# Transformer block: two attention branches, gated merge, SwiGLU feed-forward, final norm

A Trainium2 kernel in Tile, and a series of changes to it. Each change is traced through the code, then its result is given.

The kernel walks a flat list of matmul steps, each using two 128-row weight tiles; weights arrive by DMA into `raw` tiles and `split` cuts them into a float32r high and low part up to `AHEAD` steps early. TensorE accumulates three of the four high/low products in PSUM tiles of tag `acc`, while transposes use tag `tp`; with four slots each they take all eight 2 KiB banks that the Trainium skill's page "PSUM — Partial Sum Buffer" gives. Most activations live in 33 slots of tag `T`, one 4 KiB row per partition each. Follow-up work on ScalarE, VectorE and TensorE is queued by `later` and `at` for a given step and is issued ahead of that step's matmuls; the framework derives all waits from the tiles that are read and written. From `w_out` on, pairs of 512-column slabs are multiplied together, and in every pair but `wo0` and `gu0` one region of two k-chunks uses seven block products in place of eight.

## The inputs

The reference program's inputs, by name, type and shape:

~~~text
x: float32 [1, 256, 2048]
positions: int32 [1, 256]
attn_norm: float32 [1, 2048]
w_in: float32 [1, 2048, 8000]
q_norm: float32 [1, 512]
w_uq: float32 [1, 512, 1536]
kv_norm: float32 [1, 256]
w_ukv: float32 [1, 256, 2048]
w_branch_a: float32 [1, 1024, 2048]
w_branch_b: float32 [1, 1024, 2048]
w_out: float32 [1, 2048, 2048]
ffn_norm: float32 [1, 2048]
w_gate: float32 [1, 2048, 5632]
w_up: float32 [1, 2048, 5632]
w_down: float32 [1, 5632, 2048]
final_norm: float32 [2048]
~~~

## The kernel

This version passes the check below.

~~~python
import math
from contextlib import ExitStack
import numpy as np
import concourse.bass as bass
import concourse.tile as tile
from concourse import mybir
from concourse._compat import with_exitstack
from concourse.masks import make_identity
F32 = mybir.dt.float32
F32R = mybir.dt.float32r
I32 = mybir.dt.int32
AF = mybir.ActivationFunctionType
OP = mybir.AluOpType
P = 128
NT = 2
S = NT * P
D = 2048
DFF = 5632
HEADS = 8
QR, KVR, ROPE = 512, 256, 64
THETA = 500000.0
EPS = 1e-6
BIG = -3.0e38
SC_A = 128 ** -0.5
SC_B = 192 ** -0.5
CQ0 = 3 * 1024
CKV0 = CQ0 + QR
GA0 = CKV0 + KVR + ROPE
GB0 = GA0 + D
RAWS = 4
AHEAD = 3
START = 8
TAIL = 4
TSLOTS = 33
RAWS2 = 2
PLAIN = "a00 b00 a02 b02 a10 b10 a12 b12 a20 b20 a22 b22 a30 a32 b30 b32"
BETWEEN = "1 a20 5 2 a22 3 6 a30 4 7 a32 b20 b22 b30 b32"
DOWN = "a00 a02 a10 a12 a20 a22 1 a50 5 2 a52 3 6 a60 4 7 a62 b00 b02 b10 b12 b20 b22 b50 b52 b60 b62"
def _inv2pi_parts():
    from fractions import Fraction
    digits = "0.15915494309189533576888376337251436203445964574045644874766734405889679763422653509"
    r = Fraction(digits)
    parts = []
    for _ in range(5):
        e = math.floor(math.log2(float(abs(r))))
        q = Fraction(2) ** (e - 10)
        c = q * (r // q)
        parts.append(float(c))
        r -= c
    return parts
@with_exitstack
def block_kernel(ctx: ExitStack, tc, x, positions, attn_norm, w_in, q_norm, w_uq, kv_norm, w_ukv,
                 w_branch_a, w_branch_b, w_out, ffn_norm, w_gate, w_up, w_down, final_norm,
                 inv_freq, out):
    nc = tc.nc
    ctx.enter_context(tc.manual_schedule())
    consts = ctx.enter_context(tc.tile_pool(name="consts", bufs=1))
    rawp = ctx.enter_context(tc.tile_pool(name="raw", bufs=RAWS))
    splitp = ctx.enter_context(tc.tile_pool(name="split", bufs=AHEAD + 1))
    tpool = ctx.enter_context(tc.tile_pool(name="big", bufs=TSLOTS))
    attn_ctx = ctx.enter_context(ExitStack())
    work = attn_ctx.enter_context(tc.tile_pool(name="work", bufs=2))
    psum = ctx.enter_context(tc.tile_pool(name="psum", bufs=4, space=bass.MemoryType.PSUM))
    def const(shape, name, dt=F32):
        return consts.tile(shape, dt, name=name)
    def acon(shape, name, dt=F32):
        return work.tile(shape, dt, name=name, tag=name, bufs=1)
    def big(shape, name, dt=F32):
        assert int(np.prod(shape[1:])) == 1024
        return tpool.tile(shape, dt, name=name, tag="T")
    def tps(shape, name, tag="tp"):
        return psum.tile(shape, F32, name=name, tag=tag)
    f32 = lambda ap: ap.bitcast(F32)
    grow = [big([P, 1024], f"grow{i}")[:, :P] for i in range(2)]
    for g in grow:
        nc.vector.memset(g, 0.0)
    xt = [big([P, NT, 512], f"x{c}") for c in range(4)]
    def load_x(c0, n, eng):
        eng.dma_start(xt[c0 // 512][:, :, c0 % 512:c0 % 512 + n],
                      x[:, c0:c0 + n].rearrange("(t p) n -> p t n", p=P))
    load_x(0, 256, nc.scalar)
    warm = const([P, 1], "warm")
    nc.vector.memset(warm, 1.0)
    nc.scalar.activation(warm, warm, AF.Sqrt)
    ident = const([P, P], "ident")
    make_identity(nc, ident)
    posi = const([P, NT], "posi", I32)
    invf = const([P, 32], "invf")
    gcol = {"attn": 0, "q": 0, "kv": 4, "ffn": 6}
    def load_gain(key, g):
        n = g.shape[0] // P
        nc.sync.dma_start(grow[key != "attn"][gcol[key]:gcol[key] + n, :], g.rearrange("(k p) -> k p", p=P))
    load_gain("attn", attn_norm)
    mask = acon([P, 3, P], "mask")
    nc.gpsimd.memset(mask, 0.0)
    for j in (0, 2):
        nc.gpsimd.affine_select(out=mask[:, j, :], in_=mask[:, j, :], pattern=[[-1, P]],
                                compare_op=OP.is_ge, fill=BIG, base=0, channel_multiplier=1)
    maskf = mask.rearrange("p a b -> p (a b)")
    gT = {}
    def gains(i):
        g = gT[i] = const([P, P], f"gT{i}")
        gps = tps([P, P], f"gps{i}")
        nc.tensor.transpose(gps, grow[i], ident)
        nc.vector.tensor_copy(g, gps)
    def gain(key, k):
        return gT[key != "attn"][:, gcol[key] + k: gcol[key] + k + 1]
    L = {}
    def rstd(ss, n, name, apart=False):
        v, r, t = [const([P, NT], name + x) for x in ("_v", "", "_t")]
        def root():
            nc.vector.tensor_reduce(out=v, in_=ss, axis=mybir.AxisListType.X, op=OP.add)
            nc.vector.tensor_scalar(v, v, 1.0 / n, EPS, op0=OP.mult, op1=OP.add)
            if apart:
                later(1, lambda: nc.scalar.activation(t, v, AF.Sqrt))
            else:
                nc.scalar.activation(t, v, AF.Sqrt)
        def invert():
            nc.vector.reciprocal(r, t)
            nc.vector.tensor_mul(t, r, r)
            nc.vector.tensor_mul(t, t, v)
            nc.vector.tensor_scalar(t, t, -0.5, 1.5, op0=OP.mult, op1=OP.add)
            nc.vector.tensor_mul(r, r, t)
        L[name[5:] + "_v"] = v
        return r, root, invert
    junk = const([P, 512], "junk", mybir.dt.bfloat16)
    def sumsq(src, acc):
        nc.scalar.activation(junk[:, :src.shape[-1]], src, AF.Square, accum_out=acc)
    def split_out(src, hi, lo, scale=None):
        if scale is None:
            nc.scalar.copy(hi, src)
            nc.vector.tensor_sub(lo, src, f32(hi))
        else:
            nc.scalar.mul(hi, src, scale)
            nc.vector.scalar_tensor_tensor(lo, src, scale, f32(hi), op0=OP.mult, op1=OP.subtract)
    def transpose4(nat, hi, lo, name, key=None, k0=0, nk=4, j0=0, first=False):
        for j in range(j0, nk, 2):
            tp = tps([P, 2, S], f"{name}_tp{j}")
            for k in range(2):
                for t in range(NT):
                    nc.tensor.transpose(tp[:, k, t * P:(t + 1) * P],
                                        nat[:, t, (j + k) * P:(j + k + 1) * P], ident)
            if key is None:
                split_out(tp, hi[:, j:j + 2, :], lo[:, j:j + 2, :])
            else:
                gk = [gain(key, k0 + j + k) for k in range(2)]
                for k in range(2):
                    if first:
                        nc.vector.tensor_scalar(hi[:, j + k, :], tp[:, k, :], gk[k], None, op0=OP.mult)
                    else:
                        nc.scalar.mul(hi[:, j + k, :], tp[:, k, :], gk[k])
                for k in range(2):
                    nc.vector.scalar_tensor_tensor(lo[:, j + k, :], tp[:, k, :], gk[k], f32(hi[:, j + k, :]),
                                                   op0=OP.mult, op1=OP.subtract)
    def spread(d, nat, hi, lo, name, key=None, k0=0):
        for i in range(2):
            later(d + i, lambda i=i: transpose4(nat, hi, lo, name, key, k0, 2 * i + 2, 2 * i))
    def turned(nat, F, name, j, key=None, k0=0, tag="tp"):
        tp = tps([P, 2, S], f"{name}_tp{j}", tag)
        for k in range(2):
            for t in range(NT):
                nc.tensor.transpose(tp[:, k, t * P:(t + 1) * P], nat[:, t, (j + k) * P:(j + k + 1) * P], ident)
        if key is None:
            nc.scalar.copy(F[:, j:j + 2, :], tp)
        else:
            for k in range(2):
                nc.scalar.mul(F[:, j + k, :], tp[:, k, :], gain(key, k0 + j + k))
    def cut(F, name):
        hi, lo = [big([P, 4, S], name + x, F32R) for x in "hl"]
        nc.scalar.copy(hi, F)
        nc.vector.tensor_sub(lo, F, f32(hi))
        return hi, lo
    def row_sums(F0, F1, name):
        q = [big([P, 2, 4, P], f"{name}q{i}") for i in range(2)]
        o = [[big([P, 2, 4, P], f"{name}q{i}{x}", F32R) for x in "hl"] for i in range(2)]
        a11, a12, a21, a22 = F0[:, :, 0:P], F1[:, :, 0:P], F0[:, :, P:S], F1[:, :, P:S]
        v = nc.vector
        def add():
            v.tensor_add(q[0][:, 0], a21, a22)
            v.tensor_sub(q[0][:, 1], q[0][:, 0], a11)
            v.tensor_sub(q[1][:, 0], a11, a21)
            v.tensor_sub(q[1][:, 1], a12, q[0][:, 1])
        def finish():
            for i in range(2):
                nc.scalar.copy(o[i][0], q[i])
                v.tensor_sub(o[i][1], q[i], f32(o[i][0]))
        return o, add, finish
    def rope(o1, o2, x1, x2, c, s, shape, name):
        ts = [work.tile(shape, F32, name=f"{name}_{i}", tag=f"rope{i}", bufs=1) for i in range(4)]
        nc.vector.tensor_mul(ts[0], x1, c)
        nc.vector.tensor_mul(ts[1], x2, s)
        nc.vector.tensor_mul(ts[2], x2, c)
        nc.vector.tensor_mul(ts[3], x1, s)
        nc.vector.tensor_sub(o1, ts[0], ts[1])
        nc.vector.tensor_add(o2, ts[2], ts[3])
    rt = {}
    def rope_tables():
        v = nc.vector
        sh = [P, NT, 32]
        c = _inv2pi_parts()
        posf = const([P, NT], "posf")
        a, ah, al = const(sh, "ang"), const(sh, "angh", F32R), const(sh, "angl")
        scr = big([P, 1024], "turns")
        scr_i = big([P, 1024], "turns_i", I32)
        f = scr[:, 0:320].rearrange("p (i t f) -> p i t f", i=5, t=NT)
        fl = scr[:, 0:320].rearrange("p (i r) -> p i r", i=5)
        n_f, n_i = scr[:, 320:640], scr_i[:, 0:320]
        acc, tf = scr[:, 640:704], scr[:, 640:768]
        ti, tn = scr_i[:, 320:448], scr[:, 768:896]
        ahf = f32(ah)
        sc = const([P, 2, NT, 32], "sincos")
        sa = const([P, 2, NT, 16], "sincos_a")
        rt["sin"], rt["cos"] = sc[:, 0], sc[:, 1]
        rt["sin_a"], rt["cos_a"] = sa[:, 0], sa[:, 1]
        def angles():
            v.tensor_copy(posf, posi)
            for t in range(NT):
                v.tensor_scalar(a[:, t, :], invf, posf[:, t:t + 1], None, op0=OP.mult)
            v.tensor_copy(ah, a)
            v.tensor_sub(al, a, ahf)
        def products():
            for i, (src, j) in enumerate([(ahf, 0), (ahf, 1), (ahf, 2), (al, 0), (al, 1)]):
                v.tensor_scalar(f[:, i], src, c[j], None, op0=OP.mult)
            v.tensor_copy(n_i, scr[:, 0:320])
            v.tensor_copy(n_f, n_i)
            v.tensor_sub(scr[:, 0:320], scr[:, 0:320], n_f)
        def sums():
            v.tensor_add(acc, fl[:, 2], fl[:, 4])
            for src, j in ((ahf, 3), (ahf, 4), (al, 2), (al, 3)):
                v.scalar_tensor_tensor(acc, src.rearrange("p t f -> p (t f)"), c[j], acc, op0=OP.mult, op1=OP.add)
            for i in (1, 3, 0):
                v.tensor_add(acc, acc, fl[:, i])
        def wrap():
            v.tensor_scalar(scr[:, 704:768], acc, 0.25, None, op0=OP.add)
            v.tensor_copy(ti, tf)
            v.tensor_copy(tn, ti)
            v.tensor_sub(tf, tf, tn)
        def fold():
            for op, back in ((OP.is_gt, OP.subtract), (OP.is_lt, OP.add)):
                v.tensor_scalar(tn, tf, 0.5 if op == OP.is_gt else -0.5, None, op0=op)
                v.tensor_tensor(tf, tf, tn, op=back)
            v.tensor_scalar(tf, tf, 0.49999997, -0.49999997, op0=OP.min, op1=OP.max)
        def sines():
            nc.scalar.activation(sc.rearrange("p a t f -> p (a t f)"), tf, AF.Sin, scale=2.0 * math.pi)
            for i in range(2):
                v.tensor_copy(sa[:, i], sc[:, i].rearrange("p t (f two) -> p t f two", two=2)[:, :, :, 0])
        return [angles, products, sums, wrap, fold, sines]
    jobs = []
    def job(w, kt, lhs, done, name):
        jobs.append(dict(w=w, kt=kt, n=w.shape[1], lhs=lhs, done=done, name=name))
    def pair(w, kt, ops, begin, name, region, order):
        jobs.append(dict(w=w, kt=kt, ops=ops, begin=begin, name=name, region=region, order=order))
    later_q = {}
    now = [0]
    def later(d, fn):
        later_q.setdefault(now[0] + d, []).append(fn)
    def lhs_of(tiles_hi, tiles_lo):
        return lambda kt, t: (tiles_hi[kt // 4][:, kt % 4, t * P:(t + 1) * P],
                              tiles_lo[kt // 4][:, kt % 4, t * P:(t + 1) * P])
    ssx = const([P, NT, 4], "ssx")
    xh = [big([P, 4, S], f"xh{c}", F32R) for c in range(4)]
    xl = [big([P, 4, S], f"xl{c}", F32R) for c in range(4)]
    R = {}
    def x_piece(i):
        c, j = divmod(i, 2)
        transpose4(xt[c], xh[c], xl[c], f"xT{c}", "attn", 4 * c, 2 * j + 2, 2 * j, first=i == 0)
    def x_squares(c):
        for t in range(NT):
            sumsq(xt[c][:, t, :], ssx[:, t, c:c + 1])
    xlhs = lhs_of(xh, xl)
    win = lambda c0, n: w_in[:, c0:c0 + n]
    def scaled(ps, nat, r, eng="v"):
        for t in range(NT):
            if eng == "v":
                nc.vector.tensor_scalar(nat[:, t], ps[t], r[:, t:t + 1], None, op0=OP.mult)
            else:
                nc.scalar.mul(nat[:, t], ps[t], r[:, t:t + 1])
    R["x"], x_root, x_invert = rstd(ssx, D, "rstd_x")
    ssq, sskv = const([P, NT, 1], "ss_q"), const([P, NT, 1], "ss_kv")
    R["q"], q_root, q_invert = rstd(ssq, QR, "rstd_q")
    R["kv"], kv_root, kv_invert = rstd(sskv, KVR, "rstd_kv")
    def cq_done(ps):
        nat = big([P, NT, 512], "cq")
        L["cqh"], L["cql"] = [big([P, 4, S], n, F32R) for n in ("cqh", "cql")]
        def leave():
            scaled(ps, nat, R["x"])
            for t in range(NT):
                sumsq(nat[:, t, :], ssq[:, t])
        later(3, leave)
        spread(6, nat, L["cqh"], L["cql"], "cqT", "q")
        later(6, q_root)
        later(8, q_invert)
    def ckv_done(ps):
        nat = big([P, NT, 512], "ckv")
        scaled(ps, nat[:, :, :KVR + ROPE], R["x"])
        for t in range(NT):
            sumsq(nat[:, t, :KVR], sskv[:, t])
        ckv = L["ckv"] = big([P, 2, 2, S], "ckvT", F32R)
        krn = const([P, NT, ROPE], "krn")
        krs = big([P, 2, NT, 2, 2, ROPE], "krs", F32R)[:, 0]
        kr = L["kr"] = big([P, 2, 2, S], "krT", F32R)[:, 0]
        a = nat[:, :, KVR:KVR + ROPE]
        def rotate():
            rope(krn[:, :, 0:32], krn[:, :, 32:64], a[:, :, 0:32], a[:, :, 32:64], rt["cos"], rt["sin"],
                 [P, NT, 32], "krope")
            for i in range(2):
                nc.scalar.copy(krs[:, :, 0, i, :], krn)
            for i in range(2):
                nc.vector.tensor_sub(krs[:, :, 1, i, :], krn, f32(krs[:, :, 0, 0, :]))
        def turn():
            tp = tps([P, 2, S], "kr_tp")
            for l in range(2):
                for t in range(NT):
                    nc.tensor.transpose(tp[:, l, t * P:(t + 1) * P],
                                        f32(krs[:, t, l]).rearrange("p i d -> p (i d)"), ident)
            nc.scalar.copy(kr, tp)
        later(1, kv_root)
        later(2, lambda: transpose4(nat, ckv[:, 0], ckv[:, 1], "ckvT", "kv", nk=2))
        later(3, kv_invert)
        later(6, rotate)
        later(8, turn)
    gates = {}
    def gate_done(key, c):
        def done(ps):
            nat = gates[key, c] = big([P, NT, 512], f"g{key}{c}")
            scaled(ps, nat, R["x"])
        return done
    def sigmoid(key, c):
        g = gates[key, c]
        nc.scalar.activation(g, g, AF.Sigmoid)
    yT = {}
    PT = [acon([P, 2, 512], f"PT{i}", F32R) for i in range(2)]
    for p in PT:
        nc.gpsimd.memset(f32(p[:, :, 0:P]), 0.0)
    def attention(branch, h, passes, v_of, scale, d1=3, d2=2):
        st = {}
        def stage_s():
            ps = tps([P, NT, S], f"s{branch}{h}")
            for t in range(NT):
                mm = passes(t)
                for i, (l, r) in enumerate(mm):
                    nc.tensor.matmul(ps[:, t, :], lhsT=l, rhs=r, start=i == 0, stop=i == len(mm) - 1)
            s = work.tile([P, 384], F32, name=f"sm{branch}{h}", tag="s")
            mx = work.tile([P, NT], F32, name=f"mx{branch}{h}", tag="mx")
            rs = work.tile([P, NT], F32, name=f"rs{branch}{h}", tag="rs")
            sl = (slice(0, P), slice(P, 384))
            nc.vector.tensor_add(s[:, sl[0]], ps[:, 0, :P], maskf[:, sl[0]])
            for t, src, add in ((0, ps[:, 0, P:], s[:, sl[0]]), (1, ps[:, 1, :], maskf[:, sl[1]])):
                nc.vector.tensor_tensor_reduce(out=s[:, sl[t]], in0=src, in1=add, scale=1.0,
                                               scalar=BIG, op0=OP.add, op1=OP.max, accum_out=mx[:, t:t + 1])
            nc.vector.tensor_scalar(mx, mx, -scale, None, op0=OP.mult)
            for t in range(NT):
                nc.scalar.activation(s[:, sl[t]], s[:, sl[t]], AF.Exp, bias=mx[:, t:t + 1], scale=scale,
                                     accum_out=rs[:, t:t + 1])
            nc.vector.reciprocal(rs, rs)
            for t in range(NT):
                nc.vector.tensor_scalar(s[:, sl[t]], s[:, sl[t]], rs[:, t:t + 1], None, op0=OP.mult)
            st["p"] = s
            later(d1, stage_t)
        def stage_t():
            s = st["p"]
            tp = tps([P, 384], f"pT{branch}{h}")
            for i, j in enumerate((2, 0, 1)):
                nc.tensor.transpose(tp[:, i * P:(i + 1) * P], s[:, j * P:(j + 1) * P], ident)
            pt = st["pt"] = PT[h % 2]
            split_out(tp, pt[:, 0, P:512], pt[:, 1, P:512])
            later(d2, stage_y)
        def stage_y():
            yp = tps([P, S], f"y{branch}{h}")
            pt = st["pt"]
            i = 0
            for kt in range(NT):
                vh, vl = v_of(kt)
                r = slice(256, 512) if kt == 0 else slice(0, 256)
                for l, q in ((vh, 0), (vl, 0), (vh, 1)):
                    nc.tensor.matmul(yp, lhsT=l, rhs=pt[:, q, r], start=i == 0, stop=i == 5)
                    i += 1
            yh, yl = yT[branch]
            split_out(yp, yh[h // 4][:, h % 4, :], yl[h // 4][:, h % 4, :])
        stage_s()
    def scores(t, lh, ll, k):
        if t == 0:
            return [(l, k[:, :, 0:P]) for l in (lh, ll)]
        return [(lh, k[:, 0]), (lh, k[:, 1]), (ll, k[:, 0])]
    def new_y(b):
        yT[b] = ([big([P, 4, S], f"y{b}h{i}", F32R) for i in range(2)],
                 [big([P, 4, S], f"y{b}l{i}", F32R) for i in range(2)])
    def uq_done(c):
        def done(ps):
            nat = big([P, NT, 512], f"qn{c}")
            n4 = nat[:, :, :384]
            scaled(ps, n4, R["q"], "a")
            hv = n4.rearrange("p t (h d) -> p t h d", h=2)
            qrn = work.tile([P, NT, 2, ROPE], F32, name=f"qrn{c}", tag="qrn", bufs=1)
            qrs = work.tile([P, NT * 2, 2, ROPE], F32R, name=f"qrs{c}", tag="qrs", bufs=1)
            qn = L["qn", c] = big([P, 2, 2, S], f"qnT{c}", F32R)
            if c % 2 == 0:
                L["qr", c // 2] = big([P, 2, 2, S], f"qrT{c}", F32R)
            qr = L["qr", c // 2][:, c % 2]
            def rotate():
                for t in range(NT):
                    cs = rt["cos"][:, t, None, :].to_broadcast([P, 2, 32])
                    sn = rt["sin"][:, t, None, :].to_broadcast([P, 2, 32])
                    rope(qrn[:, t, :, 0:32], qrn[:, t, :, 32:64], hv[:, t, :, 128:160], hv[:, t, :, 160:192],
                         cs, sn, [P, 2, 32], f"qrope{c}{t}")
                flat = qrn.rearrange("p t h d -> p (t h) d")
                split_out(flat, qrs[:, :, 0], qrs[:, :, 1])
            def nope_T():
                tp = tps([P, 2, S], f"qn_tp{c}")
                for j in range(2):
                    for t in range(NT):
                        nc.tensor.transpose(tp[:, j, t * P:(t + 1) * P], nat[:, t, j * 192:j * 192 + P], ident)
                split_out(tp, qn[:, 0], qn[:, 1])
            def rope_T():
                tp = tps([P, 2, S], f"qr_tp{c}")
                for j in range(2):
                    for t in range(NT):
                        nc.tensor.transpose(tp[:, j, t * P:(t + 1) * P],
                                            f32(qrs[:, 2 * t + j]).rearrange("p l d -> p (l d)"), ident)
                nc.scalar.copy(qr, tp)
            later(2, nope_T)
            later(4, rotate)
            later(6, rope_T)
        return done
    def ukv_done(c):
        def done(ps):
            kn = work.tile([P, NT, 2, P], F32, name=f"kn{c}", tag="kn", bufs=1)
            vt = L["v", c] = big([P, 2, NT, 2 * P], f"v{c}", F32R)
            r = R["kv"]
            for t in range(NT):
                pv = ps[t].rearrange("p (h d) -> p h d", h=2)
                nc.scalar.mul(kn[:, t], pv[:, :, :P], r[:, t:t + 1])
                vv = vt.rearrange("p l t (h d) -> p l t h d", h=2)
                split_out(pv[:, :, P:], vv[:, 0, t], vv[:, 1, t], r[:, t:t + 1])
            kT = L["kn", c] = big([P, 2, 2, S], f"knT{c}", F32R)
            def go():
                tp = tps([P, 2, S], f"kn_tp{c}")
                for j in range(2):
                    for t in range(NT):
                        nc.tensor.transpose(tp[:, j, t * P:(t + 1) * P], kn[:, t, j, :], ident)
                split_out(tp, kT[:, 0], kT[:, 1])
            later(2, go)
            if c == 0:
                new_y("b")
            for j in range(2):
                later(7 + 3 * j, lambda j=j: mla_head(c, j))
        return done
    def mla_head(c, j):
        qn, kn, qr, kr, v = L["qn", c], L["kn", c], L["qr", c // 2][:, c % 2], L["kr"], L["v", c]
        def passes(t):
            q = slice(t * P, (t + 1) * P)
            rope_part = [(qr[:, j, q], kr[:, :, 0:P])] if t == 0 else [(qr[:, j, q], kr[:, l]) for l in range(2)]
            return scores(t, qn[:, 0, j, q], qn[:, 1, j, q], kn[:, :, j]) + rope_part
        attention("b", 2 * c + j, passes,
                  lambda kt: (v[:, 0, kt, j * P:(j + 1) * P], v[:, 1, kt, j * P:(j + 1) * P]), SC_B)
    def qk_done(key, c):
        def done(ps):
            nat = big([P, NT, 512], f"{key}a{c}")
            scaled(ps, nat, R["x"], "a")
            hv = nat.rearrange("p t (h d) -> p t h d", h=4)
            def rotate(t):
                cs = rt["cos_a"][:, t, None, :].to_broadcast([P, 4, 16])
                sn = rt["sin_a"][:, t, None, :].to_broadcast([P, 4, 16])
                rope(hv[:, t, :, 0:16], hv[:, t, :, 16:32], hv[:, t, :, 0:16], hv[:, t, :, 16:32],
                     cs, sn, [P, 4, 16], f"{key}rope{c}{t}")
            if key == "q":
                T = L[key, c] = [big([P, 4, S], f"{key}T{l}{c}", F32R) for l in "hl"]
            else:
                T = L[key, c] = [big([P, 2, 2, S], f"{key}T{i}{c}", F32R) for i in range(2)]
            for t in range(NT):
                later(4 + t, lambda t=t: rotate(t))
            if key == "q":
                spread(7, nat, T[0], T[1], f"{key}T{c}")
            else:
                for i in range(2):
                    later(7 + i, lambda i=i: transpose4(nat[:, :, 256 * i:], T[i][:, 0], T[i][:, 1],
                                                        f"{key}T{c}{i}", nk=2))
        return done
    def v_done(c):
        def done(ps):
            hi, lo = L["va", c] = [big([P, NT, 512], f"va{l}{c}", F32R) for l in "hl"]
            for t in range(NT):
                split_out(ps[t], hi[:, t], lo[:, t], R["x"][:, t:t + 1])
            if c == 0:
                new_y("a")
            for j in range(4):
                later(2 + 4 * j, lambda j=j: moba_head(c, j))
        return done
    def moba_head(c, j):
        (qh, ql), kt, (vh, vl) = L["q", c], L["k", c], L["va", c]
        def passes(t):
            q = slice(t * P, (t + 1) * P)
            return scores(t, qh[:, j, q], ql[:, j, q], kt[j // 2][:, :, j % 2])
        attention("a", 4 * c + j, passes,
                  lambda kt: (vh[:, kt, j * P:(j + 1) * P], vl[:, kt, j * P:(j + 1) * P]), SC_A)
    def wb_done(c):
        def done(ps):
            g = gates["b", c]
            for t in range(NT):
                nc.vector.tensor_mul(g[:, t], ps[t], g[:, t])
        return done
    mF, mop = {}, {}
    hop, hF, aF, aop = {}, {}, {}, {}
    ssh = const([P, NT, 4], "ssh")
    ssf = const([P, NT, 4], "ssf")
    R["h"], h_root, h_invert = rstd(ssh, D, "rstd_h", True)
    R["h0"], h0_root, h0_invert = rstd(ssh[:, :, 0:1], 512, "rstd_h0", True)
    hs = const([P, NT], "hs")
    def wa_done(c):
        def done(ps):
            a, b = gates["a", c], gates["b", c]
            for t in range(NT):
                nc.vector.tensor_mul(a[:, t], ps[t], a[:, t])
            nc.vector.tensor_add(b, a, b)
            mF[c] = big([P, 4, S], f"mF{c}")
            for i in range(2):
                later(2 + i, lambda i=i: turned(b, mF[c], f"mT{c}", 2 * i))
            def ready():
                mop[c] = cut(mF[c], f"m{c}")
                if c == 1:
                    at("wo0", 6, sums)
            def sums():
                mop["s"], add, finish = row_sums(mF[0], mF[1], "m")
                add()
                later(2, finish)
            later(4, ready)
        return done
    def h_leaves(c, ps, keys):
        h = xt[c]
        for t in range(NT):
            nc.vector.tensor_add(h[:, t], ps[keys[t]], h[:, t])
            sumsq(h[:, t], ssh[:, t, c:c + 1])
        d, e = ((6, 3), (4, 2), (2, 2), (3, 2))[c]
        if c == 0:
            later(2, h0_root)
            later(5, h0_invert)
        st = {}
        def rows():
            st["n"] = big([P, NT, 512], f"hr{c}")
            for t in range(NT):
                nc.scalar.mul(st["n"][:, t], h[:, t], R["h0"][:, t:t + 1])
            hF[c] = big([P, 4, S], f"hF{c}")
        def ready():
            hop[c] = cut(hF[c], f"h{c}")
            if c == 3:
                hop["s"], add, finish = row_sums(hF[0], hF[1], "h")
                later(2, add)
                later(4, finish)
        later(d, rows)
        for i in range(2):
            later(d + e + i, lambda i=i: turned(st["n"], hF[c], f"hT{c}", 2 * i, "ffn", 4 * c))
        later(d + e + 2, ready)
        if c == 3:
            later(1, h_root)
            later(4, h_invert)
            def both():
                nc.vector.tensor_mul(hs, L["h0_v"], R["h0"])
                nc.vector.tensor_mul(hs, hs, R["h"])
            later(5, both)
    def alone(jb, A, B):
        ps, pos = jb["accs"], jb["pos"]
        for u, dst, key in (("P1", A[:, 0], "22"), ("P5", B[:, 1], "12"), ("P6", B[:, 0], "22"), ("P7", A[:, 1], "22")):
            later(pos[u], lambda dst=dst, key=key: nc.scalar.copy(dst, ps[key]))
    def to_residual(jb, j, name):
        if jb["region"] is None:
            return
        A, B = big([P, NT, 512], f"{name}A{j}"), big([P, NT, 512], f"{name}B{j}")
        alone(jb, A, B)
        for i, x in enumerate((A, B)):
            later(jb["pos"]["P7"] + 1 + i, lambda i=i, x=x: nc.vector.tensor_add(xt[2 * j + i], xt[2 * j + i], x))
    def wout_begin(j):
        def begin(jb):
            ps, pos = jb["accs"], jb["pos"]
            to_residual(jb, j, "wo")
            later(pos["a"] + 1, lambda: h_leaves(2 * j, ps, ("11", "21")))
            later(pos["b"], lambda: h_leaves(2 * j + 1, ps, ("12", "22")))
        return begin
    def gu_begin(c):
        def begin(jb):
            ps, pos = jb["accs"], jb["pos"]
            seven = jb["region"] is not None
            A = big([P, NT, 512], f"ga{c}")
            if seven:
                B = big([P, NT, 512], f"up{c}")
                alone(jb, A, B)
            def gate():
                for t, k in enumerate(("11", "21")):
                    if seven:
                        nc.vector.tensor_add(A[:, t], ps[k], A[:, t])
                    nc.scalar.activation(A[:, t], A[:, t] if seven else ps[k], AF.Silu, scale=hs[:, t:t + 1])
                for t in range(NT):
                    nc.scalar.mul(A[:, t], A[:, t], hs[:, t:t + 1])
            def up():
                for t, k in enumerate(("12", "22")):
                    if seven:
                        nc.vector.tensor_add(B[:, t], ps[k], B[:, t])
                    nc.vector.tensor_mul(A[:, t], B[:, t] if seven else ps[k], A[:, t])
                aF[c] = big([P, 4, S], f"aF{c}")
            later(pos["a"] + 1, gate)
            later(pos["b"], up)
            for i in range(2):
                later(pos["b"] + 3 + i, lambda i=i: turned(A, aF[c], f"aT{c}", 2 * i))
        return begin
    def load_gfin():
        gf = L["gf"] = [big([P, 2, 512], f"gf{i}") for i in range(2)]
        for i in range(2):
            nc.sync.dma_start(gf[i].rearrange("p a b -> p (a b)"),
                              final_norm[i * 1024:(i + 1) * 1024].partition_broadcast(P))
    vf = const([P, NT], "vf")
    o_dram = out.rearrange("(t p) n -> p t n", p=P)
    def dn_begin(j):
        def begin(jb):
            ps, pos = jb["accs"], jb["pos"]
            to_residual(jb, j, "dn")
            def leave(i):
                h = xt[2 * j + i]
                for t in range(NT):
                    nc.vector.tensor_add(h[:, t], ps[("11", "21", "12", "22")[2 * i + t]], h[:, t])
                    sumsq(h[:, t], ssf[:, t, 2 * j + i:2 * j + i + 1])
                later(3, lambda: nc.vector.tensor_mul(h, h, L["gf"][j][:, i, None, :].to_broadcast([P, NT, 512])))
            if j == 0:
                later(pos["a"], lambda: leave(0))
                later(pos["b"], lambda: leave(1))
        return begin
    def begin_norm():
        nc.vector.tensor_reduce(out=vf, in_=ssf[:, :, 0:2], axis=mybir.AxisListType.X, op=OP.add)
        nc.vector.tensor_scalar(vf, vf, EPS * D, None, op0=OP.add)
        nc.scalar.activation(warm, warm, AF.Sqrt)
    def last_slab(t, ps):
        h, sq = xt[2][:, t], ssf[:, t, 2:3]
        nc.vector.tensor_add(h, ps, h)
        sumsq(h, sq)
        nc.vector.tensor_mul(h, h, L["gf"][1][:, 0])
        nc.vector.tensor_add(vf[:, t:t + 1], vf[:, t:t + 1], sq)
    def last_done(t, ps):
        h, g = xt[3], L["gf"][1][:, 1]
        v, r, u, ss = [const([P, n], f"{x}_f{t}") for x, n in (("v", 1), ("r", 1), ("u", 1), ("ss", 2))]
        for i in range(2):
            sl = slice(256 * i, 256 * i + 256)
            nc.vector.tensor_add(h[:, t, sl], ps[:, sl], h[:, t, sl])
            sumsq(h[:, t, sl], ss[:, i:i + 1])
        nc.vector.tensor_scalar(v, ss[:, 0:1], ss[:, 1:2], vf[:, t:t + 1], op0=OP.add, op1=OP.add)
        nc.scalar.activation(u, v, AF.Sqrt, scale=1.0 / D)
        nc.vector.reciprocal(r, u)
        nc.vector.scalar_tensor_tensor(u, r, v, r, op0=OP.mult, op1=OP.mult)
        nc.vector.tensor_scalar(u, u, -0.5 / D, 1.5, op0=OP.mult, op1=OP.add)
        nc.vector.tensor_mul(r, r, u)
        for c in (0, 1, 3, 2):
            hc = xt[c][:, t]
            if c == 0:
                nc.vector.tensor_scalar(hc, hc, r, None, op0=OP.mult)
            elif c == 3:
                nc.vector.scalar_tensor_tensor(hc, hc, r, g, op0=OP.mult, op1=OP.mult)
            else:
                nc.scalar.mul(hc, hc, r)
            nc.sync.dma_start(o_dram[:, t, c * 512:(c + 1) * 512], hc)
    job(win(CQ0, QR), 16, xlhs, cq_done, "cq")
    def gate_job(key, c):
        job(win((GA0 if key == "a" else GB0) + 512 * c, 512), 16, xlhs, gate_done(key, c), f"g{key}{c}")
    gate_job("b", 0)
    job(win(CKV0, KVR + ROPE), 16, xlhs, ckv_done, "ckv")
    fill = [lambda: gate_job("b", 2), lambda: gate_job("b", 3),
            lambda: job(win(0, 512), 16, xlhs, qk_done("q", 0), "q0"),
            lambda: job(win(1024, 512), 16, xlhs, qk_done("k", 0), "k0")]
    gate_job("b", 1)
    for c in range(4):
        job(w_uq[:, 384 * c:384 * (c + 1)], 4,
            lambda kt, t: (L["cqh"][:, kt, t * P:(t + 1) * P], L["cql"][:, kt, t * P:(t + 1) * P]),
            uq_done(c), f"uq{c}")
        job(w_ukv[:, 512 * c:512 * (c + 1)], 2,
            lambda kt, t: (L["ckv"][:, 0, kt, t * P:(t + 1) * P], L["ckv"][:, 1, kt, t * P:(t + 1) * P]),
            ukv_done(c), f"ukv{c}")
        fill[c]()
    job(win(2048, 512), 16, xlhs, v_done(0), "v0")
    ylhs = lambda b: (lambda kt, t: lhs_of(*yT[b])(kt, t))
    for c in range(4):
        job(w_branch_b[:, 512 * c:512 * (c + 1)], 8, ylhs("b"), wb_done(c), f"wb{c}")
    job(win(512, 512), 16, xlhs, qk_done("q", 1), "q1")
    job(win(1536, 512), 16, xlhs, qk_done("k", 1), "k1")
    job(win(2560, 512), 16, xlhs, v_done(1), "v1")
    for c in range(4):
        gate_job("a", c)
    for c in range(4):
        job(w_branch_a[:, 512 * c:512 * (c + 1)], 8, ylhs("a"), wa_done(c), f"wa{c}")
    slabs = lambda w, j: [w[:, 512 * c:512 * (c + 1)] for c in (2 * j, 2 * j + 1)]
    for j in range(2):
        pair(slabs(w_out, j), 16, mop, wout_begin(j), f"wo{j}", (None, (0, 1))[j], (PLAIN, BETWEEN)[j])
    for c in range(11):
        pair((w_gate[:, 512 * c:512 * (c + 1)], w_up[:, 512 * c:512 * (c + 1)]), 16, hop, gu_begin(c), f"gu{c}",
             (0, 1) if c else None, BETWEEN if c else PLAIN)
    for j in range(2):
        pair(slabs(w_down, j), 44, aop, dn_begin(j), f"dn{j}", (3, 4), DOWN)
    groups, steps = [], []
    def add_group(w, k0, nk):
        groups.append((w, k0, nk))
        return len(groups) - 1
    def add_step(jb, g, off, mm, pre=None, tag=None):
        steps.append(dict(job=jb, g=g, off=off, mm=mm, src=len(steps), pre=pre,
                          read=off == 2 and tag in ("P1", "P5", "P6", "P7")))
        if tag is not None:
            jb.setdefault("pos", {})[tag] = len(steps) - jb["step0"]
    def normal_lhs(jb, k0, t):
        return lambda k: jb["lhs"](k0 + k, t)
    def block(ops, c, k0, t):
        return lambda k: [x[:, k0 + k, t * P:(t + 1) * P] for x in ops[c]]
    def row_sum(ops, i, k0):
        return lambda k: [x[:, i % 2, k0 + k] for x in ops["s"][i // 2]]
    def pair_steps(jb):
        ops, n = jb["ops"], jb["kt"] // 4
        order = jb["order"].split()
        seven_of = jb["region"]
        r0, r1 = seven_of or (0, 0)
        done = max([r1] + [int(u[1]) for u in order if u[0] in "ab"]) + 1
        G = {}
        def get(x, c):
            if (x, c) not in G:
                G[x, c] = add_group(jb["w"][x], 4 * c, 4)
        for u in order:
            for x, c in {"1": ((0, r0), (1, r0)), "2": ((0, r1), (1, r1))}.get(u, (("ab".find(u[0]), int(u[-2:-1] or 0)),)):
                if x >= 0:
                    get(x, c)
        for c in range(done, n):
            get(0, c)
            get(1, c)
        sub = lambda o, x, y: (lambda: nc.vector.tensor_sub(raws[G[o]], raws[G[x]], raws[G[y]]))
        def seven(name, key, src, lhs, *pre):
            for k0, before in zip((0, 2), (*pre, None, None)):
                add_step(jb, G[src], k0, [(key, lhs(k0))], before, name)
        def eight(x, c, k0, tag=None):
            keys = ("11", "21") if x == 0 else ("12", "22")
            add_step(jb, G[x, c], k0, [(keys[t], block(ops, c, k0, t)) for t in range(NT)], None, tag)
        A = lambda c, t: (lambda k0: block(ops, c, k0, t))
        S_ = lambda i: (lambda k0: row_sum(ops, i - 1, k0))
        T1, T2 = sub((1, r0), (1, r0), (0, r0)), sub((1, r0), (1, r1), (1, r0))
        T3, T4 = sub((0, r0), (1, r0), (0, r0)), sub((0, r1), (0, r1), (1, r0))
        products = {"1": ("22", (0, r0), A(r0, 0), T1), "5": ("12", (1, r0), S_(1)), "2": ("11", (0, r1), A(r1, 0), T2),
                    "3": ("12", (1, r1), S_(4), T3), "6": ("22", (1, r0), S_(2), T4), "4": ("21", (0, r1), A(r1, 1)),
                    "7": ("22", (0, r0), S_(3))}
        for u in order:
            if u in products:
                seven("P" + u, *products[u])
            else:
                eight("ab".index(u[0]), int(u[1]), int(u[2]), u[0])
        for c in range(done, n):
            for x, k0 in ((0, 0), (0, 2), (1, 0), (1, 2)) if c == n - 1 else ((0, 0), (1, 0), (0, 2), (1, 2)):
                eight(x, c, k0, "ab"[x])
        jb["pos"]["a"] = max(jb["pos"].get(u, 0) for u in ("a", "P2", "P4", "P7"))
    for jb in jobs:
        jb["step0"] = len(steps)
        if "begin" in jb:
            pair_steps(jb)
            continue
        k0 = 0
        while k0 < jb["kt"]:
            nk = min(2 if len(groups) < 2 else 4, jb["kt"] - k0)
            g = add_group(jb["w"], k0, nk)
            for k in range(k0, k0 + nk, 2):
                add_step(jb, g, k - k0, [(t, normal_lhs(jb, k, t)) for t in range(NT)])
            k0 += nk
    tail = steps[-TAIL:]
    steps[-TAIL:] = [dict(st, mm=st["mm"][t:t + 1]) for t in range(NT) for st in tail]
    step_of = {jb["name"]: jb["step0"] for jb in jobs}
    for s, st in enumerate(steps):
        jb = st["job"]
        for key, _ in st["mm"]:
            jb.setdefault("first", {}).setdefault(key, s)
            jb.setdefault("last", {})[key] = s
    def at(name, d, fn):
        later_q.setdefault(step_of[name] + d, []).append(fn)
    raws, splits, uses = {}, {}, {}
    for s, st in enumerate(steps):
        if st["src"] == s:
            uses[st["g"]] = uses.get(st["g"], 0) + 1
    n_loaded, home = [0], {}
    def load(pool=rawp):
        g = n_loaded[0]
        if g >= len(groups):
            return
        n_loaded[0] += 1
        w, k0, nk = groups[g]
        home[g] = pool
        t = pool.tile([P, 4, 512], F32, name=f"raw{g}", tag="raw")
        v = t[:, :nk, :w.shape[1]]
        nc.sync.dma_start(v, w[k0 * P:(k0 + nk) * P, :].rearrange("(k p) n -> p k n", p=P))
        raws[g] = v
    def split(s):
        if s >= len(steps) or steps[s]["src"] != s:
            return
        st = steps[s]
        g = st["g"]
        if st["pre"]:
            st["pre"]()
        v = raws[g][:, st["off"]:st["off"] + 2, :]
        n = v.shape[-1]
        hi = splitp.tile([P, 2, 512], F32R, name=f"wh{s}", tag="wh")[:, :, :n]
        lo = splitp.tile([P, 2, 512], F32R, name=f"wl{s}", tag="wl")[:, :, :n]
        nc.scalar.copy(hi, v)
        nc.vector.tensor_sub(lo, v, f32(hi))
        splits[s] = (hi, lo)
        uses[g] -= 1
        if uses[g] == 0:
            del raws[g]
            load(home[g])
    load()
    load_x(256, 256, nc.sync)
    load()
    load_x(512, 512, nc.sync)
    load()
    load_x(1024, 512, nc.sync)
    load_x(1536, 512, nc.sync)
    for _ in range(3, RAWS):
        load()
    nc.sync.dma_start(posi, positions.rearrange("(t p) -> p t", p=P), allow_slow_non_contiguous=True)
    nc.sync.dma_start(invf, inv_freq.partition_broadcast(P))
    for key, g in (("q", q_norm), ("kv", kv_norm), ("ffn", ffn_norm)):
        load_gain(key, g)
    gains(0)
    x_piece(0)
    ready = [0]
    def split_until(s):
        while ready[0] <= s:
            split(ready[0])
            ready[0] += 1
    split_until(1)
    for i in range(1, 8):
        at("cq", i - 1, lambda i=i: x_piece(i))
    at("cq", 7, lambda: gains(1))
    angles, products, sums, wrap, fold, sines = rope_tables()
    for name, i, fn in (("gb0", 1, angles), ("gb0", 3, products), ("gb0", 4, sums), ("gb1", 1, wrap),
                        ("gb1", 3, fold), ("gb1", 4, sines)):
        at(name, i, fn)
    for c in range(4):
        at("cq", 3 + c, lambda c=c: x_squares(c))
        at("wb0", c, lambda c=c: sigmoid("b", c))
        at("wa0", c, lambda c=c: sigmoid("a", c))
    at("cq", 8, x_root)
    at("cq", 9, x_invert)
    def close_attention():
        attn_ctx.close()
        more = ctx.enter_context(tc.tile_pool(name="raw2", bufs=RAWS2, reuse_waits="tile"))
        for _ in range(RAWS2):
            load(more)
    at("wa0", 0, close_attention)
    def feed(j, c):
        def go():
            aop[c] = cut(aF[c], f"d{j}_{c}")
        return go
    def feed_sums():
        aop["s"], add, finish = row_sums(aF[3], aF[4], "d")
        add()
        later(2, finish)
    for j in range(2):
        at(f"dn{j}", -4, feed(j, 0))
        at(f"dn{j}", -2, feed(j, 1))
        at(f"dn{j}", 1, feed(j, 2))
        at(f"dn{j}", 6, feed(j, 5))
        at(f"dn{j}", 13, feed(j, 6))
        for c in range(7, 11):
            at(f"dn{j}", 34 + 4 * (c - 7) - 4, feed(j, c))
    for i in range(2):
        at("dn0", i, feed(0, 3 + i))
    at("dn0", 2, feed_sums)
    at("dn0", 30, load_gfin)
    at("dn1", 40, begin_norm)
    for s, st in enumerate(steps):
        now[0] = s
        jb = st["job"]
        if s == jb["step0"]:
            jb["accs"] = {}
            if "begin" in jb:
                jb["begin"](jb)
        if s >= START:
            split_until(s + AHEAD)
        while later_q.get(s):
            later_q[s].pop(0)()
        later_q.pop(s, None)
        if s < START:
            split_until(s + 2)
        hi, lo = splits[st["src"]]
        n = hi.shape[-1]
        accs = jb["accs"]
        for key, _ in st["mm"]:
            if jb["first"][key] == s:
                accs[key] = psum.tile([P, 512], F32, name=f"acc{s}_{key}", tag="acc")[:, :n]
        for i in range(2):
            for k in range(2):
                for key, lhs in st["mm"]:
                    nc.tensor.matmul(accs[key], lhsT=lhs(k)[i], rhs=hi[:, k],
                                     start=i == 0 and k == 0 and jb["first"][key] == s, stop=False,
                                     skip_group_check="begin" in jb)
        for key, lhs in st["mm"]:
            for k in range(2):
                nc.tensor.matmul(accs[key], lhsT=lhs(k)[0], rhs=lo[:, k], start=False,
                                 stop=(st["read"] or jb["last"][key] == s) and k == 1,
                                 skip_group_check="begin" in jb)
        if "begin" not in jb:
            if jb["last"][1] == s:
                jb["done"](accs)
        elif jb is jobs[-1]:
            for key, _ in st["mm"]:
                if jb["last"][key] == s and key in ("11", "12", "21", "22"):
                    (last_slab if key[1] == "1" else last_done)(int(key[0]) - 1, accs[key])
    for s in sorted(later_q):
        assert not later_q[s], s
_INS = ["x", "positions", "attn_norm", "w_in", "q_norm", "w_uq", "kv_norm", "w_ukv", "w_branch_a", "w_branch_b",
        "w_out", "ffn_norm", "w_gate", "w_up", "w_down", "final_norm"]
def kernel(**inputs):
    import concourse.bacc as _bacc
    from concourse.bass_utils import run_bass_kernel_spmd as _run
    nc = _bacc.Bacc("TRN2", target_bir_lowering=False, num_devices=1, dynamic_dma_scratch_size=1024)
    arrays, args = {}, []
    for name in _INS:
        a = np.ascontiguousarray(inputs[name])
        if name != "final_norm":
            a = a[0]
        arrays[f"in_{name}_dram"] = a
    arrays["in_inv_freq_dram"] = (THETA ** (-np.arange(0, ROPE, 2) / ROPE)).astype(np.float32)
    for name, a in arrays.items():
        args.append(nc.dram_tensor(name, a.shape, mybir.dt.from_np(a.dtype), kind="ExternalInput").ap())
    args.append(nc.dram_tensor("out_0_dram", (S, D), F32, kind="ExternalOutput").ap())
    with tile.TileContext(nc) as tc:
        block_kernel(tc, *args)
    r = _run(nc, [arrays], core_ids=[0])
    return r.results[0]["out_0_dram"].reshape(1, S, D)
~~~

## The check

Each version is built for the chip and then run in the instruction-level simulator with its race detector on. The run must end, and the outputs must be finite and agree with the reference within bounds. A version can fail by a data race (a PSUM bank conflict among them), a semaphore race, a deadlock, NaN or inf, wrong values, a read of memory that it has not written, or a refusal by the build. The simulator fills memory that was never written with NaN and refuses most reads of bytes that still belong to an earlier tile. Tile gives a tile its slot at its first write; tiles of one tag take their slots in the order in which the code first writes them, while other ready work may be reordered; a deadlock over slots is found when the kernel is built.

## Change 1, to the kernel above

~~~diff
--- before.py
+++ after.py
@@ -512,18 +512,20 @@
             for t in range(NT):
                 nc.vector.tensor_mul(a[:, t], ps[t], a[:, t])
             nc.vector.tensor_add(b, a, b)
-            mF[c] = big([P, 4, S], f"mF{c}")
-            for i in range(2):
-                later(2 + i, lambda i=i: turned(b, mF[c], f"mT{c}", 2 * i))
-            def ready():
-                mop[c] = cut(mF[c], f"m{c}")
-                if c == 1:
-                    at("wo0", 6, sums)
-            def sums():
-                mop["s"], add, finish = row_sums(mF[0], mF[1], "m")
-                add()
-                later(2, finish)
-            later(4, ready)
+            if c >= 2:
+                mF[c] = big([P, 4, S], f"mF{c}")
+                for i in range(2):
+                    later(2 + i, lambda i=i: turned(b, mF[c], f"mT{c}", 2 * i))
+                def ready():
+                    mop[c] = cut(mF[c], f"m{c}")
+                    if c == 3:
+                        mop["s"], add, finish = row_sums(mF[2], mF[3], "m")
+                        later(1, add)
+                        later(2, finish)
+                later(4, ready)
+            else:
+                mop[c] = [big([P, 4, S], f"m{c}{x}", F32R) for x in "hl"]
+                spread(2, b, *mop[c], f"mT{c}")
         return done
     def h_leaves(c, ps, keys):
         h = xt[c]
~~~

In `wa_done`, chunks 0 and 1 are now transposed straight into `mop` halves by `spread`, while chunks 2 and 3 keep `mF` and `cut`, with the row sums built from `mF[2]` and `mF[3]`. Two things are to be checked: whether each `mop` tile is written before `wo0` first reads it, and whether `mop["s"]` is made from the two chunks that the region of `wo1` names.

A `wa` job has 8 k-tiles at two a step, so four steps. Counted from the first step of `wo0`, the `wa` jobs end at -13, -9, -5 and -1. `spread(2, b, *mop[c], f"mT{c}")` writes chunk 0 at -11 and -10 and chunk 1 at -7 and -6; `ready` cuts chunk 2 at -1 and chunk 3 at 3. `PLAIN` first reads chunks 0 to 3 at steps 0, 4, 8 and 12, so every `mop` tile is written in time.

`wo1` has region `(0, 1)`. Product 1 multiplies `mop[0]`, products 2 and 4 multiply `mop[1]`, and `T1` to `T4` combine the weights of chunks 0 and 1. Products 5, 3, 6 and 7 take rows from `ops["s"]`, which `row_sums(mF[2], mF[3], "m")` fills at steps 4 and 5, ahead of product 5 at 19. These rows belong to chunks 2 and 3. For `12`, products 1, 5, 6 and 3 cancel down to a11·b12 + a12·b22 only when all rows come from chunks 0 and 1; `21` and `22` need the same. `xt[2]` and `xt[3]` receive finite but wrong sums.

Verdict: it gives wrong values.

Result: the version gave wrong values.

~~~text
output 0 (1, 256, 2048): relative error 8.665e-01 (under 2e-2 is asked for); farthest at (0, 154, 1367): -9.067320823669434 for 5.6980509757995605
~~~

## Change 2, to the kernel above

~~~diff
--- before.py
+++ after.py
@@ -35,7 +35,8 @@
 RAWS2 = 2
 PLAIN = "a00 b00 a02 b02 a10 b10 a12 b12 a20 b20 a22 b22 a30 a32 b30 b32"
 BETWEEN = "1 a20 5 2 a22 3 6 a30 4 7 a32 b20 b22 b30 b32"
-DOWN = "a00 a02 a10 a12 a20 a22 1 a50 5 2 a52 3 6 a60 4 7 a62 b00 b02 b10 b12 b20 b22 b50 b52 b60 b62"
+DOWN = ("a00 b00 a02 b02 a10 b10 a12 b12 a20 b20 a22 b22 a30 b30 a32 b32 "
+        "1 a60 5 b60 2 a62 3 b62 6 a70 4 b70 7 a72 b72")
 def _inv2pi_parts():
     from fractions import Fraction
     digits = "0.15915494309189533576888376337251436203445964574045644874766734405889679763422653509"
@@ -248,8 +249,8 @@
     jobs = []
     def job(w, kt, lhs, done, name):
         jobs.append(dict(w=w, kt=kt, n=w.shape[1], lhs=lhs, done=done, name=name))
-    def pair(w, kt, ops, begin, name, region, order):
-        jobs.append(dict(w=w, kt=kt, ops=ops, begin=begin, name=name, region=region, order=order))
+    def pair(w, kt, ops, begin, name, region, order, own=""):
+        jobs.append(dict(w=w, kt=kt, ops=ops, begin=begin, name=name, region=region, order=order, own=own))
     later_q = {}
     now = [0]
     def later(d, fn):
@@ -530,7 +531,7 @@
         for t in range(NT):
             nc.vector.tensor_add(h[:, t], ps[keys[t]], h[:, t])
             sumsq(h[:, t], ssh[:, t, c:c + 1])
-        d, e = ((6, 3), (4, 2), (2, 2), (3, 2))[c]
+        d, e = ((8, 5), (6, 4), (2, 2), (3, 2))[c]
         if c == 0:
             later(2, h0_root)
             later(5, h0_invert)
@@ -568,6 +569,17 @@
         alone(jb, A, B)
         for i, x in enumerate((A, B)):
             later(jb["pos"]["P7"] + 1 + i, lambda i=i, x=x: nc.vector.tensor_add(xt[2 * j + i], xt[2 * j + i], x))
+    def block_leaves(jb, j):
+        ps, pos, add = jb["accs"], jb["pos"], nc.vector.tensor_add
+        h0, h1 = xt[2 * j], xt[2 * j + 1]
+        A, B = big([P, NT, 512], f"dnA{j}"), big([P, NT, 512], f"dnB{j}")
+        for u, dst, key in (("P1", A[:, 0], "22p"), ("P5", B[:, 1], "12p"), ("P6", B[:, 0], "22p")):
+            later(pos[u], lambda dst=dst, key=key: nc.scalar.copy(dst, ps[key]))
+        later(pos["P3"] + 2, lambda: add(h0[:, 0], h0[:, 0], A[:, 0]))
+        later(pos["P3"] + 4, lambda: add(h1[:, 0], ps["12p"], h1[:, 0]))
+        later(pos["P6"] + 4, lambda: add(h1, h1, B))
+        later(pos["P7"] + 2, lambda: add(h0[:, 1], ps["22p"], h0[:, 1]))
+        later(pos["P7"] + 3, lambda: add(h1[:, 1], ps["22p"], h1[:, 1]))
     def wout_begin(j):
         def begin(jb):
             ps, pos = jb["accs"], jb["pos"]
@@ -611,7 +623,7 @@
     def dn_begin(j):
         def begin(jb):
             ps, pos = jb["accs"], jb["pos"]
-            to_residual(jb, j, "dn")
+            block_leaves(jb, j)
             def leave(i):
                 h = xt[2 * j + i]
                 for t in range(NT):
@@ -689,7 +701,7 @@
         pair((w_gate[:, 512 * c:512 * (c + 1)], w_up[:, 512 * c:512 * (c + 1)]), 16, hop, gu_begin(c), f"gu{c}",
              (0, 1) if c else None, BETWEEN if c else PLAIN)
     for j in range(2):
-        pair(slabs(w_down, j), 44, aop, dn_begin(j), f"dn{j}", (3, 4), DOWN)
+        pair(slabs(w_down, j), 44, aop, dn_begin(j), f"dn{j}", (4, 5), DOWN, "p")
     groups, steps = [], []
     def add_group(w, k0, nk):
         groups.append((w, k0, nk))
@@ -733,9 +745,10 @@
         S_ = lambda i: (lambda k0: row_sum(ops, i - 1, k0))
         T1, T2 = sub((1, r0), (1, r0), (0, r0)), sub((1, r0), (1, r1), (1, r0))
         T3, T4 = sub((0, r0), (1, r0), (0, r0)), sub((0, r1), (0, r1), (1, r0))
-        products = {"1": ("22", (0, r0), A(r0, 0), T1), "5": ("12", (1, r0), S_(1)), "2": ("11", (0, r1), A(r1, 0), T2),
-                    "3": ("12", (1, r1), S_(4), T3), "6": ("22", (1, r0), S_(2), T4), "4": ("21", (0, r1), A(r1, 1)),
-                    "7": ("22", (0, r0), S_(3))}
+        b22, b12 = "22" + jb["own"], "12" + jb["own"]
+        products = {"1": (b22, (0, r0), A(r0, 0), T1), "5": (b12, (1, r0), S_(1)), "2": ("11", (0, r1), A(r1, 0), T2),
+                    "3": (b12, (1, r1), S_(4), T3), "6": (b22, (1, r0), S_(2), T4), "4": ("21", (0, r1), A(r1, 1)),
+                    "7": (b22, (0, r0), S_(3))}
         for u in order:
             if u in products:
                 seven("P" + u, *products[u])
@@ -846,7 +859,7 @@
             aop[c] = cut(aF[c], f"d{j}_{c}")
         return go
     def feed_sums():
-        aop["s"], add, finish = row_sums(aF[3], aF[4], "d")
+        aop["s"], add, finish = row_sums(aF[4], aF[5], "d")
         add()
         later(2, finish)
     for j in range(2):
~~~

The down projection moves its seven products to region (4, 5), late in `DOWN`, accumulates products 1, 3, 5, 6 and 7 under keys `22p` and `12p`, and adds those through `block_leaves`. Two things are to be checked: whether every `aop` entry is fed before the first step that reads it, and whether the accumulators open at once under tag `acc` fit the `bufs=4` slots of `psum`.

Each product takes two steps. From the start of `dn0`, chunks 0 to 3 are read at 0, 4, 8 and 12, `aop[4]` at 16, chunk 6 at 18, `aop["s"]` at 19, `aop[5]` at 22 and chunk 7 at 30. Their feeds run at -4, -2, 1, 0, 1, 13, 2 (finished at 4), 6 and 30, and a step's queue precedes its matmuls. Chunks 8 to 10 come four steps early. Every entry is fed in time.

Step 0 opens `11` and `21`, step 1 opens `12` and `22`. Chunk 10 still adds to them, so `leave(0)` reads at 48 and `leave(1)` at 50; until then all four `acc` slots are held. Step 16 first writes `22p`, a fifth `acc` tile, and `12p` follows at 19.

Product 1 waits and keeps the `wh` slots of steps 16 and 17. Steps 18 and 19 hold the other two. Even if `a60` ran and gave back step 18's, that slot would go to step 20, and product 5, next in line for `acc`, would keep 19 and 20. Either way the four `wh` slots stay full, so the weights of step 47, the last for `11`, are never split. `22p` waits for `11`, `11` for those weights, the weights for product 1: a deadlock.

Verdict: it deadlocks.

Result: the version deadlocked.

~~~text
DeadlockException: Deadlock detected!
Tile raw207_9080 (needed by I-9081, InstDMACopy from kernel.py::797) is waiting for a slot of tag 'raw' of pool 'raw' (bufs=4); all of that tag's slots are held by raw202_8799, raw203_8863, raw204_8881, raw205_8931.
Tile acc462_22p_9020 (needed by I-9021, InstMatmult from kernel.py::901) is waiting for a slot of tag 'acc' of pool 'psum' (bufs=4); all of that tag's slots are held by acc446_11_8705, acc446_21_8706, acc447_12_8731, acc447_22_8732.
Tile wh466_9027 (needed by I-9029, InstTensorCopy from kernel.py::810) is waiting for a slot of tag 'wh' of pool 'split' (bufs=4); all of that tag's slots are held by wh462_8964, wh463_8984, wh464_9000, wh465_9016.
If the tiles on a line above must be live at the same time, raise bufs= for their tag or give some of them another tag.
[cut]
~~~

## Change 3, to the kernel above

This one passes the check and is taken as given; later changes start from it.

~~~diff
--- before.py
+++ after.py
@@ -35,7 +35,8 @@
 RAWS2 = 2
 PLAIN = "a00 b00 a02 b02 a10 b10 a12 b12 a20 b20 a22 b22 a30 a32 b30 b32"
 BETWEEN = "1 a20 5 2 a22 3 6 a30 4 7 a32 b20 b22 b30 b32"
-DOWN = "a00 a02 a10 a12 a20 a22 1 a50 5 2 a52 3 6 a60 4 7 a62 b00 b02 b10 b12 b20 b22 b50 b52 b60 b62"
+DOWN = ("a00 b00 a02 b02 a10 b10 a12 b12 a20 b20 a22 b22 a30 b30 a32 b32 "
+        "1 a60 5 b60 2 a62 3 b62 6 a70 4 b70 7 a72 b72")
 def _inv2pi_parts():
     from fractions import Fraction
     digits = "0.15915494309189533576888376337251436203445964574045644874766734405889679763422653509"
@@ -248,8 +249,8 @@
     jobs = []
     def job(w, kt, lhs, done, name):
         jobs.append(dict(w=w, kt=kt, n=w.shape[1], lhs=lhs, done=done, name=name))
-    def pair(w, kt, ops, begin, name, region, order):
-        jobs.append(dict(w=w, kt=kt, ops=ops, begin=begin, name=name, region=region, order=order))
+    def pair(w, kt, ops, begin, name, region, order, own=""):
+        jobs.append(dict(w=w, kt=kt, ops=ops, begin=begin, name=name, region=region, order=order, own=own))
     later_q = {}
     now = [0]
     def later(d, fn):
@@ -530,7 +531,7 @@
         for t in range(NT):
             nc.vector.tensor_add(h[:, t], ps[keys[t]], h[:, t])
             sumsq(h[:, t], ssh[:, t, c:c + 1])
-        d, e = ((6, 3), (4, 2), (2, 2), (3, 2))[c]
+        d, e = ((8, 5), (6, 4), (2, 2), (3, 2))[c]
         if c == 0:
             later(2, h0_root)
             later(5, h0_invert)
@@ -568,6 +569,17 @@
         alone(jb, A, B)
         for i, x in enumerate((A, B)):
             later(jb["pos"]["P7"] + 1 + i, lambda i=i, x=x: nc.vector.tensor_add(xt[2 * j + i], xt[2 * j + i], x))
+    def block_leaves(jb, j):
+        ps, pos, add = jb["accs"], jb["pos"], nc.vector.tensor_add
+        h0, h1 = xt[2 * j], xt[2 * j + 1]
+        A, B = big([P, NT, 512], f"dnA{j}"), big([P, NT, 512], f"dnB{j}")
+        for u, dst, key in (("P1", A[:, 0], "22p"), ("P5", B[:, 1], "12p"), ("P6", B[:, 0], "22p")):
+            later(pos[u], lambda dst=dst, key=key: nc.scalar.copy(dst, ps[key]))
+        later(pos["P3"] + 2, lambda: add(h0[:, 0], h0[:, 0], A[:, 0]))
+        later(pos["P3"] + 4, lambda: add(h1[:, 0], ps["12p"], h1[:, 0]))
+        later(pos["P6"] + 4, lambda: add(h1, h1, B))
+        later(pos["P7"] + 2, lambda: add(h0[:, 1], ps["22p"], h0[:, 1]))
+        later(pos["P7"] + 3, lambda: add(h1[:, 1], ps["22p"], h1[:, 1]))
     def wout_begin(j):
         def begin(jb):
             ps, pos = jb["accs"], jb["pos"]
@@ -611,7 +623,7 @@
     def dn_begin(j):
         def begin(jb):
             ps, pos = jb["accs"], jb["pos"]
-            to_residual(jb, j, "dn")
+            block_leaves(jb, j)
             def leave(i):
                 h = xt[2 * j + i]
                 for t in range(NT):
@@ -689,7 +701,7 @@
         pair((w_gate[:, 512 * c:512 * (c + 1)], w_up[:, 512 * c:512 * (c + 1)]), 16, hop, gu_begin(c), f"gu{c}",
              (0, 1) if c else None, BETWEEN if c else PLAIN)
     for j in range(2):
-        pair(slabs(w_down, j), 44, aop, dn_begin(j), f"dn{j}", (3, 4), DOWN)
+        pair(slabs(w_down, j), 44, aop, dn_begin(j), f"dn{j}", (4, 5), DOWN, "p")
     groups, steps = [], []
     def add_group(w, k0, nk):
         groups.append((w, k0, nk))
@@ -733,9 +745,10 @@
         S_ = lambda i: (lambda k0: row_sum(ops, i - 1, k0))
         T1, T2 = sub((1, r0), (1, r0), (0, r0)), sub((1, r0), (1, r1), (1, r0))
         T3, T4 = sub((0, r0), (1, r0), (0, r0)), sub((0, r1), (0, r1), (1, r0))
-        products = {"1": ("22", (0, r0), A(r0, 0), T1), "5": ("12", (1, r0), S_(1)), "2": ("11", (0, r1), A(r1, 0), T2),
-                    "3": ("12", (1, r1), S_(4), T3), "6": ("22", (1, r0), S_(2), T4), "4": ("21", (0, r1), A(r1, 1)),
-                    "7": ("22", (0, r0), S_(3))}
+        b22, b12 = "22" + jb["own"], "12" + jb["own"]
+        products = {"1": (b22, (0, r0), A(r0, 0), T1), "5": (b12, (1, r0), S_(1)), "2": ("11", (0, r1), A(r1, 0), T2),
+                    "3": (b12, (1, r1), S_(4), T3), "6": (b22, (1, r0), S_(2), T4), "4": ("21", (0, r1), A(r1, 1)),
+                    "7": (b22, (0, r0), S_(3))}
         for u in order:
             if u in products:
                 seven("P" + u, *products[u])
@@ -846,20 +859,19 @@
             aop[c] = cut(aF[c], f"d{j}_{c}")
         return go
     def feed_sums():
-        aop["s"], add, finish = row_sums(aF[3], aF[4], "d")
+        aop["s"], add, finish = row_sums(aF[4], aF[5], "d")
         add()
         later(2, finish)
     for j in range(2):
-        at(f"dn{j}", -4, feed(j, 0))
-        at(f"dn{j}", -2, feed(j, 1))
-        at(f"dn{j}", 1, feed(j, 2))
-        at(f"dn{j}", 6, feed(j, 5))
-        at(f"dn{j}", 13, feed(j, 6))
-        for c in range(7, 11):
-            at(f"dn{j}", 34 + 4 * (c - 7) - 4, feed(j, c))
-    for i in range(2):
-        at("dn0", i, feed(0, 3 + i))
-    at("dn0", 2, feed_sums)
+        for c in (0, 1, 2, 3):
+            at(f"dn{j}", 4 * c - 4, feed(j, c))
+        at(f"dn{j}", 15, feed(j, 6))
+        at(f"dn{j}", 25, feed(j, 7))
+        for c in range(8, 11):
+            at(f"dn{j}", 38 + 4 * (c - 8) - 4, feed(j, c))
+    at("dn0", 6, feed(0, 4))
+    at("dn0", 9, feed(0, 5))
+    at("dn0", 11, feed_sums)
     at("dn0", 30, load_gfin)
     at("dn1", 40, begin_norm)
     for s, st in enumerate(steps):
@@ -881,7 +893,8 @@
         accs = jb["accs"]
         for key, _ in st["mm"]:
             if jb["first"][key] == s:
-                accs[key] = psum.tile([P, 512], F32, name=f"acc{s}_{key}", tag="acc")[:, :n]
+                accs[key] = psum.tile([P, 512], F32, name=f"acc{s}_{key}",
+                                      tag="tp" if str(key).endswith("p") else "acc")[:, :n]
         for i in range(2):
             for k in range(2):
                 for key, lhs in st["mm"]:
~~~

## Change 4, on top of change 3

~~~diff
--- before.py
+++ after.py
@@ -531,7 +531,7 @@
         for t in range(NT):
             nc.vector.tensor_add(h[:, t], ps[keys[t]], h[:, t])
             sumsq(h[:, t], ssh[:, t, c:c + 1])
-        d, e = ((8, 5), (6, 4), (2, 2), (3, 2))[c]
+        d, e = ((6, 3), (4, 2), (2, 2), (3, 2))[c]
         if c == 0:
             later(2, h0_root)
             later(5, h0_invert)
~~~

The delays `d` and `e` in `h_leaves` for chunks 0 and 1 go from (8, 5) and (6, 4) to (6, 3) and (4, 2). Two things are to be checked: whether `R["h0"]` is computed before `rows` scales chunks 0 and 1 by it, and whether the earlier first writes of `hr`, `hF` and `hop` leave the slots of tag `T` free of a circular wait.

`wo0` has 16 steps. `h_leaves` for chunk 0 runs one step ahead of `wo1`, for chunk 1 at its step 0. Counted from `wo1`, `h0_root` comes at 1, its deferred `Sqrt` at 2 and `h0_invert` at 4. `rows` falls at -1 + 6 = 5 for chunk 0 and 0 + 4 = 4 for chunk 1. Step 4 thus holds `h0_invert`, appended at -1, and chunk 1's `rows`, appended at 0. `later_q[s].pop(0)()` takes the older first, so `R["h0"]` is written ahead of both scalings in the code and the tracked dependency makes them wait.

Chunk 1 is transposed at 6 and 7 and cut at 8; chunk 0 is transposed at 8 and 9 and cut at 10. Even with all of `mop` alive, `wo1` holds four `xt`, twelve `mop` tiles, `A`, `B`, two `hr`, two `hF` and four `hop` halves: 26 of 33. In `gu0`, four `xt`, eight `hop`, four `hF`, two `hr`, `ga0` and six row-sum tiles make at most 25. Every release these first writes use lies in earlier code, so no circle forms.

Verdict: it passes the check.

Result: the version passed the check.

## Change 5, on top of change 3

~~~diff
--- before.py
+++ after.py
@@ -623,7 +623,7 @@
     def dn_begin(j):
         def begin(jb):
             ps, pos = jb["accs"], jb["pos"]
-            block_leaves(jb, j)
+            to_residual(jb, j, "dn")
             def leave(i):
                 h = xt[2 * j + i]
                 for t in range(NT):
~~~

`dn_begin` calls `to_residual` in place of `block_leaves`, so `alone` does the copies out of PSUM and two adds bring them into `xt`. Two things are to be checked: whether the accumulators that `alone` reads hold exactly the product sums wanted at P1, P5, P6 and P7, and whether the final contents of `22p` and `12p` reach the residual.

In the version it starts from, `jb["own"]` is `"p"`, so `b22` is `"22p"` and `b12` is `"12p"`: products 1, 6 and 7 go to `22p`, products 5 and 3 to `12p`. The `b` steps of `DOWN` write `12` and `22` from step 1 on. `alone` reads `ps["22"]` at steps 18, 30 and 36 and `ps["12"]` at 21. At 18 and 21 these hold the ordinary block sums of chunks 0 to 3. At 30, `22` also has chunk 6, and at 36 half of chunk 7. None of the four reads returns the product sum that its name stands for.

`to_residual` then adds `A` and `B` to `xt[2 * j]` and `xt[2 * j + 1]` at 37 and 38. The other readers, `leave`, `last_slab` and `last_done`, take `11`, `21`, `12` and `22`. Products 1, 5, 3, 6 and 7 therefore end in PSUM tiles that are released unread; only 2, in `11`, and 4, in `21`, reach the residual.

All the tiles read were written and the order is tracked, so the outputs are finite. All four blocks of each pair are wrong.

Verdict: it gives wrong values.

Result: the version gave wrong values.

~~~text
output 0 (1, 256, 2048): relative error 6.038e-01 (under 2e-2 is asked for); farthest at (0, 182, 356): -6.130471706390381 for 2.9610328674316406
~~~

## Change 6, on top of change 3

~~~diff
--- before.py
+++ after.py
@@ -859,7 +859,7 @@
             aop[c] = cut(aF[c], f"d{j}_{c}")
         return go
     def feed_sums():
-        aop["s"], add, finish = row_sums(aF[4], aF[5], "d")
+        aop["s"], add, finish = row_sums(aF[3], aF[4], "d")
         add()
         later(2, finish)
     for j in range(2):
~~~

`feed_sums` builds `aop["s"]` from `aF[3]` and `aF[4]` in place of `aF[4]` and `aF[5]`. Two things are to be checked: whether both `aF` tiles that `row_sums` reads are written and still held when `add` runs, and whether `aop["s"]` combines the same two chunks as the weight differences and single-block products of `dn0` and `dn1`.

`aF[3]` is written by `turned` at steps 3 and 4 of `gu4`, and `aF[4]` at the same steps of `gu5`. In `dn0`, `feed(0, 3)` reads `aF[3]` at 8, `feed(0, 4)` reads `aF[4]` at 6, and `add` reads both at 11. `feed(1, 3)` reads `aF[3]` again at step 8 of `dn1`, and a tile keeps its slot until its last reader. Both sources are complete and held when `add` runs.

The `dn` jobs of the version it starts from have region `(4, 5)`. Product 1 multiplies `aop[4]`, products 2 and 4 multiply `aop[5]`, and `T1` to `T4` combine the weight groups of chunks 4 and 5. Products 5, 3, 6 and 7 take rows from `aop["s"]`, finished at 13 and first read at 19. It now holds sums of `aF[3]` as the first column and `aF[4]` as the second, each one chunk too low.

Block 22 is products 1, 6, 7 and 5, and reduces to a21·b12 + a22·b22 only when rows and weights share both chunks. Blocks 12 and 21 fail likewise, in both `dn0` and `dn1`, which use the same `aop["s"]`. The values are finite and wrong.

Verdict: it gives wrong values.

Result: the version gave wrong values.

~~~text
output 0 (1, 256, 2048): relative error 5.191e-01 (under 2e-2 is asked for); farthest at (0, 97, 849): -6.267521381378174 for 1.961106777191162
~~~
